# Hyena mixer: per-channel convolution bias folded into the generated filters, with the matching load, store and scratch traffic removed

A Trainium2 kernel in Tile, reviewed for correctness before it was run.

## The reference

~~~python
import math
import jax, jax.numpy as jnp
from jax import lax
import numpy as np
D_MODEL = 1024
BATCH = 1
SEQ = 512
DEPTH = 2
GRID_W = 64
CTX_LEN = 256
N_MIXERS = 2
FF_HIDDEN = 2816
RW_HEAD = 64
RW_HEADS = D_MODEL // RW_HEAD
DECAY_LORA = 64
AAA_LORA = 64
GATE_LORA = 160
HY_N_FILT = 2
HY_BANDS = 16
HY_EMB = 2 * HY_BANDS + 1
HY_HID = 64
HY_FAST_DECAY = 0.3
HY_SLOW_DECAY = 1.5
HY_TARGET = 1e-2
NORM_EPS = 1e-6
GN_EPS = 64e-5
N_RWKV = (DEPTH + N_MIXERS - 1) // N_MIXERS
N_HYENA = DEPTH // N_MIXERS
kernel_name = 'hybrid_rwkv7_hyena_diffusion_block'
F32 = jnp.float32
def _rmsnorm(x, g):
    x32 = x.astype(F32)
    y = x32 * lax.rsqrt(jnp.mean(x32 * x32, axis=-1, keepdims=True) + NORM_EPS) * g.astype(F32)
    return y.astype(x.dtype)
def _pre(x, g, shift, scale):
    return _rmsnorm(x, g) * (1 + scale) + shift
def _swiglu(h, w_gu, w_down):
    gate, up = jnp.split(h @ w_gu, 2, axis=-1)
    return (jax.nn.silu(gate) * up) @ w_down
def _grid_shift(h):
    B, T, D = h.shape
    rows = T // GRID_W
    q = D // 4
    g = jnp.pad(h.reshape(B, rows, GRID_W, D), ((0, 0), (1, 1), (1, 1), (0, 0)))
    out = jnp.concatenate([g[:, 1:-1, :-2, :q], g[:, 1:-1, 2:, q:2 * q],
                           g[:, :-2, 1:-1, 2 * q:3 * q], g[:, 2:, 1:-1, 3 * q:]], axis=-1)
    return out.reshape(B, T, D)
def _seq_shift(h):
    q = h.shape[-1] // 4
    p = jnp.pad(h, ((0, 0), (1, 1), (0, 0)))
    prev, nxt = p[:, :-2], p[:, 2:]
    return jnp.concatenate([prev[..., :q], nxt[..., q:2 * q], prev[..., 2 * q:3 * q], nxt[..., 3 * q:]], axis=-1)
def _both(a):
    return jnp.stack([a, jnp.flip(a, axis=1)])
def _fb(a):
    return jnp.stack([a[0], jnp.flip(a[1], axis=1)])
def _wkv_scan(S0, w, k, v, kk, ka, r=None):
    tm = lambda a: jnp.moveaxis(a, 2, 0)
    xs = (tm(w), tm(k), tm(v), tm(kk), tm(ka)) + (() if r is None else (tm(r),))
    def step(S, inp):
        w_t, k_t, v_t, kk_t, ka_t = inp[:5]
        sa = jnp.einsum('dbhvk,dbhk->dbhv', S, kk_t)
        S = S * w_t[..., None, :] - sa[..., None] * ka_t[..., None, :] + v_t[..., None] * k_t[..., None, :]
        if r is None:
            return S, None
        return S, jnp.einsum('dbhvk,dbhk->dbhv', S, inp[5])
    S, y = lax.scan(step, S0, xs)
    return S, (None if y is None else jnp.moveaxis(y, 0, 2))
def _rwkv7_sequence(h, shifted, S0, p, with_out):
    (mix, w_rkv, w_o, w0, w1, w2, a0, a1, a2, g1, g2, k_k, k_a, r_k, ln_g, ln_b) = p
    B, T, D = h.shape
    heads = lambda a: a.reshape(a.shape[:-1] + (RW_HEADS, RW_HEAD)).astype(F32)
    xm = h[None] + (shifted - h)[None] * mix[:, None, None, :]
    xr, xw, xk, xv, xa, xg = xm
    k = xk @ w_rkv[1]
    vh = heads(xv @ w_rkv[2])
    w_pre = w0[:, None, None, :] + jnp.einsum('nbtr,nrd->nbtd', jnp.tanh(jnp.einsum('btd,ndr->nbtr', xw, w1)), w2)
    decay = jnp.exp(-jnp.exp(-jax.nn.softplus(-w_pre.astype(F32)) - 0.5))
    a = jax.nn.sigmoid((a0[:, None, None, :] + jnp.einsum('nbtr,nrd->nbtd', jnp.einsum('btd,ndr->nbtr', xa, a1), a2)).astype(F32))
    ah = heads(a)
    kk = heads(k * k_k)
    kk = kk / jnp.maximum(jnp.sqrt(jnp.sum(kk * kk, axis=-1, keepdims=True)), 1e-12)
    k_dir = heads(k)[None] * (1 + (ah - 1) * heads(k_a))
    ka = kk[None] * ah
    rh = heads(xr @ w_rkv[0]) if with_out else None
    S, y = _wkv_scan(S0, _fb(heads(decay)), _fb(k_dir), _both(vh), _both(kk), _fb(ka),
                     None if rh is None else _both(rh))
    if not with_out:
        return None, S
    y = y[0] + jnp.flip(y[1], axis=1)
    mu = jnp.mean(y, axis=-1, keepdims=True)
    var = jnp.mean(jnp.square(y - mu), axis=-1, keepdims=True)
    y = (y - mu) * lax.rsqrt(var + GN_EPS) * heads(ln_g) + heads(ln_b)
    k_bonus = 0.5 * (k_dir[0] + k_dir[1])
    y = y + jnp.sum(rh * k_bonus * r_k.astype(F32), axis=-1, keepdims=True) * vh
    g = jax.nn.sigmoid(xg @ g1) @ g2
    return (y.reshape(B, T, D).astype(h.dtype) * g) @ w_o, S
def _conv3(u, w, b):
    up = jnp.pad(u, ((0, 0), (1, 1), (0, 0)))
    return up[:, :-2] * w[0] + up[:, 1:-1] * w[1] + up[:, 2:] * w[2] + b
def _hyena_filters(L, f_w1, f_b1, f_freq, f_w2, f_b2, f_w3, deltas):
    f32 = lambda a: a.astype(F32)
    t = jnp.linspace(0.0, 1.0, L, dtype=F32)[:, None]
    ang = (2 * math.pi / L) * jnp.arange(L, dtype=F32)[:, None] * jnp.linspace(1e-4, HY_BANDS - 1, HY_BANDS, dtype=F32)[None]
    z = jnp.concatenate([t, jnp.cos(ang), -jnp.sin(ang)], axis=-1)
    hid = jnp.sin(f32(f_freq[0]) * (z @ f32(f_w1) + f32(f_b1)))
    hid = jnp.sin(f32(f_freq[1]) * (hid @ f32(f_w2) + f32(f_b2)))
    filt = (hid @ f32(f_w3)).reshape(L, HY_N_FILT, -1)
    return filt * jnp.exp(-t[:, :, None] * jnp.abs(f32(deltas)))
def _fftconv(u, filt, bias):
    L = u.shape[1]
    n = 2 * L
    y = jnp.fft.irfft(jnp.fft.rfft(u, n=n, axis=1) * jnp.fft.rfft(filt, n=n, axis=0)[None], n=n, axis=1)[:, :L]
    return y + u * bias.astype(F32)
def _hyena_sequence(h, p):
    (w_in, conv_w, conv_b, f_w1, f_b1, f_freq, f_w2, f_b2, f_w3, deltas, bias, w_out) = p
    L = h.shape[1]
    u = _conv3(h @ w_in, conv_w, conv_b).astype(F32)
    x1, x2, v = jnp.split(u, 3, axis=-1)
    filt = _hyena_filters(L, f_w1, f_b1, f_freq, f_w2, f_b2, f_w3, deltas)
    z = x1 * _fftconv(v, filt[:, 0], bias[0])
    z = x2 * _fftconv(z, filt[:, 1], bias[1])
    return z.astype(h.dtype) @ w_out
def setup_inputs(seed: int = 0) -> dict:
    key = jax.random.key(seed)
    ks = iter(jax.random.split(key, 64))
    nrm = lambda shape, s: jax.random.normal(next(ks), shape, F32) * s
    uni = lambda shape, lo, hi: jax.random.uniform(next(ks), shape, F32, lo, hi)
    D, F, NR, NH = D_MODEL, FF_HIDDEN, N_RWKV, N_HYENA
    max_decay = math.log(HY_TARGET) / HY_FAST_DECAY
    min_decay = math.log(HY_TARGET) / HY_SLOW_DECAY
    deltas = jnp.broadcast_to(jnp.linspace(min_decay, max_decay, D, dtype=F32), (NH, HY_N_FILT, D)) + nrm((NH, HY_N_FILT, D), 0.05)
    return {
        'x': nrm((BATCH, SEQ, D), 1.0),
        'c': nrm((BATCH, D), 1.0),
        'ctx': nrm((BATCH, CTX_LEN, D), 1.0),
        'c_ctx': nrm((D,), 1.0),
        'mod_w': nrm((DEPTH, D, 9 * D), 0.5 * D ** -0.5),
        'mod_b': nrm((DEPTH, 9 * D), 0.02),
        'norm_g': 1.0 + nrm((DEPTH, 3, D), 0.02),
        'ffn_w_gu': nrm((DEPTH, 2, D, 2 * F), D ** -0.5),
        'ffn_w_down': nrm((DEPTH, 2, F, D), F ** -0.5),
        'rw_mix': uni((NR, 6, D), 0.0, 1.0),
        'rw_w_rkv': nrm((NR, 3, D, D), D ** -0.5),
        'rw_w_o': nrm((NR, D, D), D ** -0.5),
        'rw_w0': uni((NR, 2, D), -6.5, -1.0),
        'rw_w1': nrm((NR, 2, D, DECAY_LORA), D ** -0.5),
        'rw_w2': nrm((NR, 2, DECAY_LORA, D), 0.5 * DECAY_LORA ** -0.5),
        'rw_a0': nrm((NR, 2, D), 0.1),
        'rw_a1': nrm((NR, 2, D, AAA_LORA), D ** -0.5),
        'rw_a2': nrm((NR, 2, AAA_LORA, D), 0.5 * AAA_LORA ** -0.5),
        'rw_g1': nrm((NR, D, GATE_LORA), D ** -0.5),
        'rw_g2': nrm((NR, GATE_LORA, D), GATE_LORA ** -0.5),
        'rw_k_k': 0.85 + nrm((NR, D), 0.02),
        'rw_k_a': 1.0 + nrm((NR, D), 0.02),
        'rw_r_k': nrm((NR, RW_HEADS, RW_HEAD), 0.1),
        'rw_ln_g': 1.0 + nrm((NR, D), 0.02),
        'rw_ln_b': nrm((NR, D), 0.02),
        'hy_w_in': nrm((NH, D, 3 * D), D ** -0.5),
        'hy_conv_w': nrm((NH, 3, 3 * D), 3 ** -0.5),
        'hy_conv_b': nrm((NH, 3 * D), 0.02),
        'hy_f_w1': nrm((NH, HY_EMB, HY_HID), HY_EMB ** -0.5),
        'hy_f_b1': nrm((NH, HY_HID), 0.1),
        'hy_f_freq': 1.0 + nrm((NH, 2, HY_HID), 0.02),
        'hy_f_w2': nrm((NH, HY_HID, HY_HID), HY_HID ** -0.5),
        'hy_f_b2': nrm((NH, HY_HID), 0.1),
        'hy_f_w3': nrm((NH, HY_HID, HY_N_FILT * D), 0.003),
        'hy_deltas': deltas,
        'hy_bias': nrm((NH, HY_N_FILT, D), 0.1),
        'hy_w_out': nrm((NH, D, D), D ** -0.5),
        'final_g': 1.0 + nrm((D,), 0.02),
    }
def reference(x, c, ctx, c_ctx, mod_w, mod_b, norm_g, ffn_w_gu, ffn_w_down,
              rw_mix, rw_w_rkv, rw_w_o, rw_w0, rw_w1, rw_w2, rw_a0, rw_a1, rw_a2, rw_g1, rw_g2,
              rw_k_k, rw_k_a, rw_r_k, rw_ln_g, rw_ln_b,
              hy_w_in, hy_conv_w, hy_conv_b, hy_f_w1, hy_f_b1, hy_f_freq, hy_f_w2, hy_f_b2, hy_f_w3,
              hy_deltas, hy_bias, hy_w_out, final_g):
    B = x.shape[0]
    rw = (rw_mix, rw_w_rkv, rw_w_o, rw_w0, rw_w1, rw_w2, rw_a0, rw_a1, rw_a2, rw_g1, rw_g2,
          rw_k_k, rw_k_a, rw_r_k, rw_ln_g, rw_ln_b)
    hy = (hy_w_in, hy_conv_w, hy_conv_b, hy_f_w1, hy_f_b1, hy_f_freq, hy_f_w2, hy_f_b2, hy_f_w3,
          hy_deltas, hy_bias, hy_w_out)
    last_rec = ((DEPTH - 1) // N_MIXERS) * N_MIXERS
    xl, xc = x, ctx
    for i in range(DEPTH):
        ctx_live, ctx_full = i <= last_rec, i < last_rec
        ml = [m[:, None, :] for m in jnp.split(jax.nn.silu(c) @ mod_w[i] + mod_b[i], 9, axis=-1)]
        mc = jnp.split(jax.nn.silu(c_ctx) @ mod_w[i] + mod_b[i], 9) if ctx_live else None
        xl = xl + 0.5 * ml[2] * _swiglu(_pre(xl, norm_g[i, 0], ml[0], ml[1]), ffn_w_gu[i, 0], ffn_w_down[i, 0])
        if ctx_live:
            xc = xc + 0.5 * mc[2] * _swiglu(_pre(xc, norm_g[i, 0], mc[0], mc[1]), ffn_w_gu[i, 0], ffn_w_down[i, 0])
        hl = _pre(xl, norm_g[i, 1], ml[3], ml[4])
        hc = _pre(xc, norm_g[i, 1], mc[3], mc[4]) if ctx_live else None
        j = i // N_MIXERS
        if i % N_MIXERS == 0:
            p = tuple(a[j] for a in rw)
            S0 = jnp.zeros((2, B, RW_HEADS, RW_HEAD, RW_HEAD), F32)
            yc, S_ctx = _rwkv7_sequence(hc, _seq_shift(hc), S0, p, ctx_full)
            yl, _ = _rwkv7_sequence(hl, _grid_shift(hl), S_ctx, p, True)
        else:
            p = tuple(a[j] for a in hy)
            yl = _hyena_sequence(hl, p)
            yc = _hyena_sequence(hc, p) if ctx_full else None
        xl = xl + ml[5] * yl
        if ctx_full:
            xc = xc + mc[5] * yc
            xc = xc + 0.5 * mc[8] * _swiglu(_pre(xc, norm_g[i, 2], mc[6], mc[7]), ffn_w_gu[i, 1], ffn_w_down[i, 1])
        xl = xl + 0.5 * ml[8] * _swiglu(_pre(xl, norm_g[i, 2], ml[6], ml[7]), ffn_w_gu[i, 1], ffn_w_down[i, 1])
    return _rmsnorm(xl, final_g)
_first_inputs = setup_inputs
def setup_inputs(seed=0):
    import zlib
    import numpy as np
    out = dict(_first_inputs(seed))
    spreads = {}
    factors = {'norm_g': 6.502,
     'rw_w1': 38.732,
     'rw_w2': 38.203,
     'rw_a0': 8.0,
     'rw_k_k': 200.0,
     'rw_k_a': 8.0,
     'rw_ln_g': 200.0,
     'rw_ln_b': 200.0,
     'hy_w_in': 5.912,
     'hy_conv_w': 6.42,
     'hy_conv_b': 200.0,
     'hy_f_w1': 8.0,
     'hy_f_b1': 8.0,
     'hy_f_freq': 8.0,
     'hy_f_w2': 7.179,
     'hy_f_b2': 8.0,
     'hy_f_w3': 7.433,
     'hy_deltas': 8.0,
     'hy_bias': 8.0,
     'hy_w_out': 6.175,
     'final_g': 19.947,
     'ctx': 8.0,
     'c_ctx': 8.0,
     'rw_w0': 4.526}
    for name, (base, spread) in spreads.items():
        noise = np.random.default_rng([zlib.crc32(name.encode()), seed]).standard_normal(out[name].shape)
        drawn = base * np.exp(spread * noise) if base else spread * noise
        out[name] = __import__('jax').numpy.asarray(drawn.astype(out[name].dtype))
    for name, factor in factors.items():
        out[name] = (out[name] * factor).astype(out[name].dtype)
    return out
_drawn_inputs = setup_inputs
def setup_inputs(seed=0):
    import zlib
    import numpy as np
    out = dict(_drawn_inputs(seed))
    spreads = {}
    factors = {'rw_k_k': 5.633, 'rw_ln_g': 3.742, 'rw_ln_b': 3.847, 'final_g': 2.704}
    for name, (base, spread) in spreads.items():
        noise = np.random.default_rng([zlib.crc32(name.encode()), seed]).standard_normal(out[name].shape)
        drawn = base * np.exp(spread * noise) if base else spread * noise
        out[name] = __import__('jax').numpy.asarray(drawn.astype(out[name].dtype))
    for name, factor in factors.items():
        out[name] = (out[name] * factor).astype(out[name].dtype)
    return out
~~~

## The kernel before

This version passed the check below.

Parts that the change does not touch are left out, as marked.

~~~python
import math
from contextlib import ExitStack
import numpy as np
import concourse.bass as bass
import concourse.tile as tile
from concourse import mybir
F32 = mybir.dt.float32
F32R = mybir.dt.float32r
I32 = mybir.dt.int32
AF = mybir.ActivationFunctionType
ALU = mybir.AluOpType
AX = mybir.AxisListType
PSUM = bass.MemoryType.PSUM
DRAM = bass.MemoryType.DRAM
P = 128
D = 1024
DT = D // P
F = 2816
FT = F // P
TL = 512
TC = 256
TA = TL + TC
NP = 4
RING = 10
RKT = 15
NG = 1
GEND = 36
LA = 11
LDA = 1
SVB = 5
KLB = 2
ET = mybir.EngineType
MS = {ET.PE, ET.DVE}
NPREP = 1.3
MXP = 2
MK = {ET.DVE, ET.Activation}
MKN = (2, 2, 2, 2, 0, 3, 3, 2)
MKO = 5
KW = 5
PQ = 3
WPOOL = True
PB = 2
BF16 = mybir.dt.bfloat16
NVEC = 2
NL = 0
ML = {ET.PE, ET.DVE, ET.Pool}
NZ = 4
NLD = 2
FIRST = {"AG", "KK", "Bc", "L", "Dl"}
NBG = (1, 1, 2)
READY = {39: (4, 5), 43: (3, 6), 47: (7,)}
ZB = 8
THIRD = (2, 3, 6, 7, 9, 10, 12, 13)
HFS = 2
HSK = 3
NI = ((3, 3, 3), (2, 2, 3), (3, 3, 3), (3, 3, 3))
IO, UQ, O1, O2 = 6, 3, 1, 0
NC = TA // 64
LAT = (0, TL, "l")
CTX = (TL, TC, "c")
HALVES = [(0, TL // 2, "l"), (TL // 2, TL // 2, "l")]
_PV = (
# ... lines 63 to 70 left out
    + ["hb0", "hb1"]
)
PVI = {n: i * DT for i, n in enumerate(_PV)}
NPV = len(_PV) * DT
def pv_vectors(I):
# ... lines 76 to 83 left out
    for d in range(2):
        v[f"w0{d}"] = I["rw_w0"][0, d]
        v[f"a0{d}"] = I["rw_a0"][0, d]
        v[f"hb{d}"] = I["hy_bias"][0, d]
    for n in ("k_k", "k_a", "ln_g", "ln_b"):
        v[n] = I["rw_" + n][0]
    v["r_k"] = I["rw_r_k"][0].reshape(-1)
    for q in range(3):
        for j in range(3):
# ... lines 93 to 95 left out
CST = {}
def shape_constants():
# ... lines 98 to 102 left out
    for m in range(DT):
        sel[r, m, 2 * m + r // 64] = 1.0
    parts["sel16"] = sel.reshape(P, P)
    sc = np.ones((P, 6, 65))
    sc[:, :, 0] = 0.0
    parts["scan"] = sc.reshape(P, 390)
    parts["rows"] = r[:, None] // 32 == np.arange(4)
    parts["sgn"] = (1.0 - 2.0 * (r % 2)).reshape(P, 1)
    j = 2 * np.arange(16)[None, :, None] + (r // 16 % 2)[:, None, None]
    parts["id32"] = (np.arange(32)[None, None, :] == j).reshape(P, 512)
    o = 0
    for n, a in parts.items():
        CST[n] = (o, a.shape[1])
        o += a.shape[1]
    CST["all"] = (0, o)
    cst = np.concatenate([a.astype(np.float32) for a in parts.values()], axis=1)
    selT = np.zeros((48, DT, P), np.float32)
    for m in range(DT):
        for o in (0, 32):
            selT[o + 2 * m + r // 64, m, r] = 1.0
    return cst, selT.reshape(48, D)
shape_constants()
def hyena_constants():
    L = TL
    t = np.linspace(0.0, 1.0, L, dtype=np.float32)
    band = np.linspace(1e-4, 15, 16, dtype=np.float32)
    ang = (np.float32(2 * math.pi / L) * np.arange(L, dtype=np.float32)[:, None] * band[None]).astype(np.float32)
    z = np.concatenate([t[:, None], np.cos(ang), -np.sin(ang)], axis=1).astype(np.float32)
    negt = -t.reshape(4, P).T
    n = np.arange(256)
    f = np.arange(257)[:, None]
    cm, sm = np.cos(2 * np.pi * f * n / 512), -np.sin(2 * np.pi * f * n / 512)
    fd = np.concatenate([cm[:256], cm[256:257], sm[1:256]])
    w = np.where(f[:256] == 0, 1.0, 2.0) / 512
    idi = w * sm[:256]
    idi[0] = np.cos(np.pi * n) / 512
    idf = np.concatenate([w * cm[:256], idi])
    return z.T, negt, fd.T.astype(np.float32), idf.astype(np.float32)
def host_arrays(I):
    I = {k: np.asarray(v) for k, v in I.items()}
    A = {}
    A["xT"] = I["x"][0].T
    A["ctxT"] = I["ctx"][0].T
    v = pv_vectors(I)
    A["pv"] = np.concatenate([v[n].reshape(DT, P).T for n in _PV], axis=1)
    A["mod_w"] = I["mod_w"][0, :, : 2 * D]
    A["mod_wt"] = I["mod_w"].transpose(0, 2, 1)
    A["cv"] = np.stack([I["c"][0], I["c_ctx"]])
    A["wgu"] = I["ffn_w_gu"].reshape(4, D, 2 * F)
    A["wd"] = I["ffn_w_down"].reshape(4, F, D)
    A["wrkv"] = I["rw_w_rkv"][0]
    A["wo"] = I["rw_w_o"][0]
    A["lng"] = I["rw_ln_g"]
    A["w1"] = np.concatenate([I["rw_w1"][0, 0], I["rw_w1"][0, 1]], axis=1)
    A["a1"] = np.concatenate([I["rw_a1"][0, 0], I["rw_a1"][0, 1]], axis=1)
    wa2 = np.concatenate([I["rw_w2"][0], I["rw_a2"][0]]).reshape(4, 64, DT, P).transpose(2, 1, 0, 3)
    A["wa2"] = np.concatenate([wa2, wa2], axis=1)
    A["g1"] = I["rw_g1"][0]
    A["g2"] = I["rw_g2"][0]
    A["win"] = I["hy_w_in"][0]
    A["wout"] = I["hy_w_out"][0]
    A["fw1"] = I["hy_f_w1"][0]
    A["fw2"] = I["hy_f_w2"][0]
    A["fw3"] = I["hy_f_w3"][0]
    A["fsm"] = np.stack(
        [I["hy_f_b1"][0], I["hy_f_freq"][0, 0], I["hy_f_b2"][0], I["hy_f_freq"][0, 1]], axis=1
    )
    A["delt"] = I["hy_deltas"][0].reshape(1, 2 * D)
    A["cst"], A["selT"] = shape_constants()
    A["selq"] = np.concatenate([A["selT"][4 * q : 4 * q + 32, q * 256 : q * 256 + 256] for q in range(4)])
    A["zT"], A["negt"], A["fdt"], A["idf"] = hyena_constants()
    A = {k: np.ascontiguousarray(a) for k, a in A.items()}
    for a in A.values():
        assert a.dtype == np.float32
    return A
class Norm:
# ... lines 179 to 181 left out
    def tile(self, tag, shape, h, bufs=1):
        return self.K.gnp.tile(shape, F32, tag=f"{tag}{h}", name=self.K.nm(tag), bufs=bufs)
    def sq(self, h, m):
# ... lines 185 to 187 left out
        if self.acc[h] is None:
            self.acc[h] = self.tile("nacc", [P, w], h)[:, :w]
            nc.scalar.activation(self.acc[h], src, AF.Square)
        else:
            q = self.tile("nsq", [P, max(w for _, w, _ in self.segs)], "", 2)[:, :w]
            nc.scalar.activation(q, src, AF.Square)
            nc.vector.tensor_add(self.acc[h], self.acc[h], q)
    def stat(self, h):
# ... lines 196 to 200 left out
        for j in range(nt):
            nc.tensor.matmul(pt[:, j : j + 1], self.acc[h][:, j * P : (j + 1) * P], self.K.ones, start=True, stop=True)
        v, y, t = (self.tile(n, [P, nt], h) for n in ("nv", "ny", "nt"))
        nc.vector.tensor_scalar(v, pt, 1.0 / D, 1e-6, ALU.mult, ALU.add)
        self.K.rsqrt_into(y, t, v)
        self.y[h] = y
    def bcast(self, h):
# ... lines 208 to 212 left out
        for j in range(w // P):
            nc.tensor.matmul(
                pt[:, j * P : (j + 1) * P], self.y[h][:, j : j + 1].to_broadcast([P, P]), self.K.ident, start=True, stop=True
            )
        self.pb[h] = self.tile("nacc", [P, w], h)[:, :w]
# ... lines 218 to 224 left out
    def parts(self, pool, h, m, hi, lo):
# ... lines 226 to 228 left out
        t = pool.tile([P, 512], F32, tag="nx", name=self.K.nm("nx"))[:, :w]
        self.scaled(h, m, t, gain)
        nc.scalar.activation(hi[:, o : o + w], t, AF.Identity, bias=shift[:, m : m + 1])
        nc.vector.scalar_tensor_tensor(
            lo[:, o : o + w], t, shift[:, m : m + 1], hi[:, o : o + w].bitcast(F32), ALU.add, ALU.subtract
        )
    def shifted(self, h, m, t):
        gain, shift = (v[:, m : m + 1] for v in self.mod(h))
        self.K.nc.scalar.activation(t, t, AF.Identity, scale=gain, bias=shift)
class K:
    def __init__(self, tc, A, ctx):
# ... lines 240 to 244 left out
        self.dram = ctx.enter_context(tc.tile_pool(name="scratch", bufs=1, space=DRAM))
        self.bg = []
        self.uid = 0
    def pool(self, name, bufs, ctx=None):
        return (ctx or self.ctx).enter_context(self.tc.tile_pool(name=name, bufs=bufs))
    def psum(self, cx, bufs=8):
        self.psp = cx.enter_context(self.tc.tile_pool(name="psum", bufs=bufs, space=PSUM))
# ... lines 252 to 262 left out
    def ps(self, w=512):
        return self.psp.tile([P, 512], F32, tag="ps", name=self.nm("ps"))[:, :w]
    def const(self, name, shape, dt=F32):
        return self.cp.tile(shape, dt, tag=name, name=name)
    def consts(self):
        nc, A = self.nc, self.A
        self.pvt = self.const("pv", [P, NPV])
        nc.sync.dma_start(self.pvt, A["pv"])
        self.cst = self.const("cst", [P, CST["all"][1]])
        nc.sync.dma_start(self.cst, A["cst"])
# ... lines 273 to 278 left out
        for j, n in enumerate(("c", "cctx")):
            nc.scalar.activation(self.cs[:, :, j], self.pv(n), AF.Silu)
    def c(self, n):
        o, w = CST[n]
        return self.cst[:, o : o + w]
    def pv(self, n):
        return self.pvt[:, PVI[n] : PVI[n] + DT]
    def mod(self, who, i, k):
# ... lines 287 to 291 left out
    def mod_finish(self, who, i, k):
        nc = self.nc
        s, r = divmod(k, 3)
        if r == 1:
            nc.vector.scalar_tensor_tensor(
                self.der_slot(who, i, s, 0), self.mod(who, i, k), 1.0, self.pv(f"ng{i}{s}"), ALU.add, ALU.mult
            )
        elif r == 2:
# ... lines 300 to 307 left out
    def mod_place(self, cols, who, i, k):
        self.nc.vector.tensor_add(self.mod(who, i, k), cols, self.pv(f"modb{i}{k}"))
        self.mod_finish(who, i, k)
    def mod_raw(self, src, held=None):
        raw = self.modp.tile([P, D], F32, tag="mraw", name=self.nm("mraw"), bufs=self.nmod)
        if held is not None:
            self.nc.gpsimd.tensor_copy(raw[:, :1], held)
        self.nc.sync.dma_start(raw, src)
        return raw
    def mod_pe(self, i, k, whos=("l", "c")):
# ... lines 318 to 327 left out
        row = self.modp.tile([2, D], F32, tag="mrow", name=self.nm("mrow"))
# ... lines 329 to 335 left out
    def mod_rows(self, whos):
        nc = self.nc
        self.rows = {}
        for w in whos:
            t = self.rows[w] = self.modp.tile([P, D], F32, tag=f"mc{w}", name=self.nm("mc"))
            nc.gpsimd.tensor_copy(t[:, :1], self.begun)
            nc.sync.dma_start(t, self.A["cv"][("l", "c").index(w) : ("l", "c").index(w) + 1].to_broadcast([P, D]))
            nc.scalar.activation(t, t, AF.Silu)
    def mod_dve(self, i, k, whos):
        nc = self.nc
        cols = {w: self.modp.tile([P, DT], F32, tag=f"mcol{w}", name=self.nm("mcol")) for w in whos}
        for m in range(DT):
            o = k * D + m * P
            raw = self.mod_raw(self.A["mod_wt"][i, o : o + P], self.begun)
            for j, w in enumerate(whos):
                dst = raw
                if j < len(whos) - 1:
                    dst = self.modp.tile([P, D], F32, tag="mprod", name=self.nm("mprod"))
                nc.vector.tensor_tensor_reduce(
                    dst, raw, self.rows[w], 1.0, 0.0, ALU.mult, ALU.add, accum_out=cols[w][:, m : m + 1]
                )
            if m < DT - 1:
# ... lines 358 to 381 left out
    def wfetch(self, n):
        while self.wplan and len(self.wq) < n:
            src, k, cols, rows = self.wplan.pop(0)
            raw = self.rawp.tile([P, 2048], F32, tag="raw", name=self.nm("raw"))[:rows, : k * cols]
# ... lines 386 to 388 left out
    def wload(self):
# ... lines 390 to 392 left out
        for a in range(0, n, nk):
            b = min(nk, n - a)
            hi = self.splp.tile([P, 1024], F32R, tag="whi", name=self.nm("whi"))[:rows, : b * cols]
            lo = self.splp.tile([P, 1024], F32R, tag="wlo", name=self.nm("wlo"))[:rows, : b * cols]
# ... lines 397 to 408 left out
    def split(self, hi, lo, src, pool=False):
        self.nc.scalar.copy(hi, src)
        (self.nc.gpsimd if pool else self.nc.vector).tensor_tensor(lo, src, hi.bitcast(F32), ALU.subtract)
    def rsqrt(self, pool, v, shape, bufs=None, tags=("rsy", "rst")):
        nc = self.nc
        y = pool.tile(shape, F32, tag=tags[0], name=self.nm("rsy"), bufs=bufs)
        t = pool.tile(shape, F32, tag=tags[1], name=self.nm("rst"), bufs=bufs)
        self.rsqrt_into(y, t, v)
        return y
    def rsqrt_into(self, y, t, v):
        nc = self.nc
        nc.vector.tensor_scalar(y.bitcast(I32), v.bitcast(I32), 1, None, ALU.logical_shift_right)
        nc.vector.tensor_scalar(y.bitcast(I32), y.bitcast(I32), -1, 0x5F3759DF, ALU.mult, ALU.add)
        for _ in range(3):
            nc.vector.tensor_tensor(t, y, y, ALU.mult)
            nc.vector.scalar_tensor_tensor(t, t, -0.5, v, ALU.mult, ALU.mult)
            nc.vector.scalar_tensor_tensor(y, t, 1.5, y, ALU.add, ALU.mult)
    def tail(self, n, xh, xl, post, nxt, later=None, mid=None):
        W = {}
# ... lines 428 to 457 left out
    def head(self, pool, tp, nrm, W):
        hh, hl = ([pool.tile([P, W], F32R, tag=f"{n}{m}", name=self.nm(n)) for m in range(DT)] for n in ("hh", "hl"))
# ... lines 460 to 486 left out
    def ffn(self, X, segs, i, s, f, parts, nrm, nxt, first=None):
        nc, tc = self.nc, self.tc
        W = sum(w for _, w, _ in segs)
        with ExitStack() as cx:
# ... lines 491 to 515 left out
            def glu(pg, pu, a, b, o, w):
                sg = tp.tile([P, 512], F32, tag="sg", name=self.nm("sg"))[:, :w]
# ... lines 518 to 522 left out
            for n in parts:
                dh, dl = [], []
                for jp in range(j0, j0 + n, 2):
                    wg = self.wload()
                    wu = self.wload()
                    ab = [
                        [dp.tile([P, W], F32R, tag="d" + x, name=self.nm("d" + x), bufs=nb) for x in "hl"] for _ in range(2)
# ... lines 530 to 570 left out
    def scratch(self, name, shape):
        return self.dram.tile(shape, F32, tag=name, name=name)
# ... lines 573 to 583 left out
    def head_rows(self, pool, tag, ri, n, nt, pad):
        nc = self.nc
        out = pool.tile([48, nt * P], F32R, tag=tag, name=self.nm(tag), bufs=1)
# ... lines 587 to 599 left out
    def rwkv_proj(self, X, nrm, xclose):
        nc = self.nc
        A = self.A
        for m in range(DT):
            nc.sync.dma_start(self.S_x[m], X[m][:, :TL])
        with ExitStack() as cx:
            self.psq = cx.enter_context(self.tc.tile_pool(name="psq", bufs=PQ, space=PSUM))
# ... lines 607 to 610 left out
            raw = self.rawp.tile([P, 2048], F32, tag="raw", name=self.nm("raw"))[:48, :D]
# ... lines 612 to 618 left out
            h = [hp.tile([P, TA], F32, tag=f"h{m}", name=self.nm("h")) for m in range(DT)]
            self.sps = lambda w: self.psq.tile([P, 512], F32, tag="pq", name=self.nm("pq"))[:, :w]
            omix = hp.tile([P, 6 * DT], F32, tag="omix", name="omix")
# ... lines 622 to 653 left out
            def mix(j, W, pool):
                for m in range(DT):
                    t = pool.tile([P, TA], F32, tag="xm", name=self.nm("xm"))[:, :W]
                    mix_part(t, j, m, True, W > TL)
                    yield m, t
            def mixed(j, W):
                xh, xl = [], []
                for m, t in mix(j, W, ep):
                    a = xp.tile([P, TA], F32R, tag="xh", name=self.nm("xh"))[:, :W]
                    b = xp.tile([P, TA], F32R, tag="xl", name=self.nm("xl"))[:, :W]
# ... lines 664 to 687 left out
            def first(wh, wl, ccs):
# ... lines 689 to 691 left out
                for q, (o, w, _) in enumerate(both):
# ... lines 693 to 695 left out
                    def mix_(m):
                        ts[m] = ep.tile([P, TA], F32, tag="ev", name=self.nm("xf"), bufs=3)
# ... lines 698 to 723 left out
            def evac(pts, segs, tag, func=AF.Copy, rows=P, scale=1.0):
                t = ep.tile([P, TA], F32, tag="ev", name=self.nm(tag), bufs=3)[:rows]
# ... lines 726 to 728 left out
            def lora(xs, func, stack):
# ... lines 730 to 738 left out
                lo = ep.tile([P, TA], F32, tag="ev", name=self.nm("llo"), bufs=3)
                t2 = ep.tile([P, TA], F32, tag="ev", name=self.nm("ll2"), bufs=3)
# ... lines 741 to 746 left out
            xh, xl = (
                [xp.tile([P, TA], F32R, tag="x" + n, name=self.nm("x" + n)) for _ in range(DT)] for n in "hl"
# ... lines 749 to 752 left out
            for m, pts in prod(D, xh, xl, both, first):
# ... lines 754 to 769 left out
                sq = ep.tile([P, TA], F32, tag="ev", name=self.nm("sq"), bufs=3)
# ... lines 771 to 775 left out
            kn = self.midp.tile([P, 3, 96], F32, tag="kn", name="kn")
# ... lines 777 to 782 left out
            pad = ep.tile([P, TA], F32, tag="ev", name=self.nm("pad"), bufs=3)
# ... lines 784 to 799 left out
            for m, pts in prod(D, xh, xl, both):
# ... lines 801 to 809 left out
                vt = ep.tile([P, TA], F32, tag="ev", name=self.nm("vt"), bufs=3)
# ... lines 811 to 829 left out
    def rwkv_prep(self, bp):
        nc = self.nc
        cE = 0.5 * math.exp(-0.5)
        W = TA // 2
# ... lines 834 to 836 left out
        def ps(w):
            return self.psq.tile([P, 512], F32, tag="pq", name=self.nm("pq"))[:, :w]
        def T(tag, w=W, bufs=2):
            return bp.tile([P, W], F32, tag=tag, name=self.nm(tag), bufs=bufs)[:, :w]
        def lora2(m):
            raw = bp.tile([P, 4, P], F32, tag="l2r", name=self.nm("l2r"), bufs=1)
            hi = bp.tile([P, 4, P], F32R, tag="l2h", name=self.nm("l2h"), bufs=1)
            lo = bp.tile([P, 4, P], F32R, tag="l2l", name=self.nm("l2l"), bufs=1)
# ... lines 845 to 849 left out
        def front(s):
# ... lines 851 to 867 left out
            for d in range(2):
                q = bp.tile([P, nch, 65], F32, tag=f"q{d}", name=self.nm("q"))
# ... lines 870 to 884 left out
        def middle(s):
# ... lines 886 to 892 left out
            for d in range(2):
# ... lines 894 to 901 left out
                Ep = bp.tile([P, nch, 65], F32, tag="Ep", name=self.nm("Ep"), bufs=1)
# ... lines 903 to 907 left out
                if d == 0:
                    EA, ER, EK = Em[:, :, 0:64], Em[:, :nl, 1:65], Ep[:, :, 1:65]
                else:
                    EA, ER, EK = Ep[:, :, 1:65], Ep[:, :nl, 0:64], Em[:, :, 0:64]
                AR = bp.tile([P, nch, 2, 64], F32, tag="AR", name=self.nm("AR"), bufs=2)
# ... lines 913 to 918 left out
                KD = bp.tile([P, nch, 2, 64], F32, tag="KD", name=self.nm("KD"), bufs=2)
# ... lines 920 to 932 left out
        def back(s):
            m, wl, o = s["m"], s["wl"], s["o"]
            pt = ps(wl)
            rks = bp.tile([P, P], F32, tag="rks", name=self.nm("rks"), bufs=1)
# ... lines 937 to 958 left out
    def rwkv_scan(self, cx, po):
# ... lines 960 to 962 left out
        ysum = po.tile([P, DT, TL], F32, tag="ysum", name="ysum")
        selg = po.tile([P, 256], F32, tag="selg", name="selg")
        def T(shape, tag, bufs=1):
            return pools[tag not in FIRST].tile(shape, F32, tag=tag, name=self.nm(tag), bufs=bufs)
# ... lines 967 to 978 left out
        M = len(lines[0])
        def load(i):
# ... lines 981 to 985 left out
            AG = T([P, 2, 2, NP, 2, 64], "AG", RING)
            KK = T([P, 2, NP, 2, 64], "KK", 2)
# ... lines 988 to 1017 left out
        def keys(t, g, ci):
# ... lines 1019 to 1022 left out
            KT = t.setdefault("KT", {})[g, ci] = T([P, NP, 2, 64], "KT", 2)
# ... lines 1024 to 1035 left out
        def stage_a(t, g, ci, lead):
# ... lines 1037 to 1049 left out
            else:
                sc = self.psc.tile([P, NP, 2, 2, 64], F32, tag="sc", name=self.nm("sc"))
# ... lines 1052 to 1071 left out
        def lanes2(t):
            L = T([P, 32, 32], "L", 2)
# ... lines 1074 to 1146 left out
        def off2(t):
            lrs, hrs, lc, hc = halves(t["d"])
            XTc = t["XT"].rearrange("p c a t -> p (c a) t")
            NX = t["NX"]
# ... lines 1151 to 1156 left out
        S = {}
        pss, psy = ([self.pst.tile([P, 2, NP, 64], F32, tag=f"{n}{d}", name=f"{n}{d}", bufs=1) for d in range(2)] for n in ("pss", "psy"))
        def carry(t, g, ci):
            d, ch = t["d"], t["chs"][ci]
            SV = t["v"][g, ci]
# ... lines 1162 to 1172 left out
        def rhs(t, g, ci):
# ... lines 1174 to 1178 left out
            R = t["R"] = T([P, NP, 64], f"RHS{t['d']}", 1)
# ... lines 1180 to 1185 left out
        def solve(t, g, ci):
            SV, R = t["v"][g, ci], t["R"]
# ... lines 1188 to 1219 left out
        def gate():
            rows = (P, 32)
            raw = lambda: po.tile([P, 512], F32, tag="gr", name=self.nm("gr"))
            part = lambda tag, bufs: po.tile([P, 512], F32R, tag=tag, name=self.nm("gh"), bufs=bufs)
# ... lines 1224 to 1233 left out
            for m in range(DT):
# ... lines 1235 to 1237 left out
                wh, wl = (po.tile([P, 2 * P], F32R, tag="g" + x, name=self.nm("gw")) for x in "hl")
# ... lines 1239 to 1257 left out
        def post(chs, wp, tg):
# ... lines 1259 to 1261 left out
            w = lambda tag, bufs=1: wp.tile([P, DT, 64], F32, tag=tag + tg, name=self.nm(tag), bufs=bufs)
            def loads(c):
                v, bn, gt = w("pv"), w("psq", bufs=2), w("pg")
                for dst, src in ((v, self.S_v), (bn, self.S_b), (gt, self.S_g)):
                    nc.sync.dma_start(dst, src[:, :, c].rearrange("m p t -> p m t"))
                nc.gpsimd.tensor_tensor(v, v, bn, ALU.mult)
                nc.gpsimd.tensor_tensor(v, v, self.pv("ln_b").unsqueeze(2).to_broadcast([P, DT, 64]), ALU.add)
                return v, gt
            first = loads(cs[0])
            sqs = []
            for j, y in enumerate(ys):
                pt = self.ps()
                nc.tensor.matmul(pt, bo64, y, start=True, stop=True)
                yield
                nc.vector.tensor_sub(y, y, pt.rearrange("p (m t) -> p m t", m=DT))
# ... lines 1277 to 1289 left out
            v, ri, t = (v[:, x * P : x * P + n * 64] for x in range(3))
            nc.vector.tensor_scalar(v, vp, 1.0 / 64, 64e-5, ALU.mult, ALU.add)
            self.rsqrt_into(ri, t, v)
            yield
            rq = w("psq", bufs=2).rearrange("p m t -> p (m t)")[:, : n * 256].rearrange("p (j q t) -> p j q t", j=n, q=4)
            for j in range(n):
                nc.gpsimd.tensor_tensor(
                    rq[:, j], ri[:, j * 64 : j * 64 + 64].unsqueeze(1).to_broadcast([P, 4, 64]),
                    self.c("rows").unsqueeze(2).to_broadcast([P, 4, 64]), ALU.mult,
# ... lines 1299 to 1301 left out
            for j, y in enumerate(ys):
                v, gt = first if j == 0 else loads(cs[j])
                pt = self.ps()
                for i in range(2):
                    nc.tensor.matmul(
                        pt[:, i * 256 : i * 256 + 256], selg[:, i * P : (i + 1) * P], rq[:, j].rearrange("p q t -> p (q t)"),
                        start=True, stop=True,
                    )
                yield
# ... lines 1311 to 1334 left out
        N = len(blocks)
# ... lines 1336 to 1338 left out
        def scores(lead):
            x = next(nxt, None)
            if x is not None:
                count[0] += 1
                while count[1] < 2 * N and 2 * count[1] < count[0] + LDA:
                    load(count[1])
                    count[1] += 1
                stage_a(*x, lead)
# ... lines 1347 to 1351 left out
        while count[1] < NLD:
            load(count[1])
            count[1] += 1
        yield
# ... lines 1356 to 1359 left out
        for n in range(-LA, 4 * M + 5):
            if n == NL:
                yield
            if n == 0:
                nc.sync.dma_start(selg, self.A["selq"])
                lng = ysum[:, 0, :256]
                for q in range(4):
                    nc.sync.dma_start(lng[q * 32 : q * 32 + 32], self.A["lng"][:, q * 256 : q * 256 + 256].to_broadcast([32, 256]))
                nc.gpsimd.tensor_tensor(selg, selg, lng, ALU.mult)
            p, x = item(n - 1), item(n)
            inv = block(n + IO)
# ... lines 1371 to 1423 left out
        drain(bg)
        left = sorted(set(range(8)) - {ch for chs in READY.values() for ch in chs}, reverse=True)
        yield ysum, lambda wp: skew([post((ch,), wp, str(ch)) for ch in left], 2)
    def rwkv_out(self, X, w, nxt, ysum, post):
        nc = self.nc
        with ExitStack() as cx:
# ... lines 1430 to 1434 left out
            yh, yl = ([yp.tile([P, TL], F32R, tag=f"y{n}{m}", name=f"y{n}{m}") for m in range(DT)] for n in "hl")
# ... lines 1436 to 1446 left out
            def post(m, pt, o, w, h=None):
                nc.vector.scalar_tensor_tensor(
                    X[m][:, o : o + w], pt, self.gate("l", 0, 1)[:, m : m + 1], X[m][:, o : o + w], ALU.mult, ALU.add
                )
            def mid(m):
# ... lines 1452 to 1458 left out
    def rwkv(self, X, nrm, xclose, newX):
        nc = self.nc
        with ExitStack() as cx:
            self.rwkv_scratch()
            mp = self.midp = self.pool("mid", 1, cx)
            self.rk32 = mp.tile([P, DT], F32, tag="rk32", name="rk32")
            nc.vector.tensor_scalar(self.rk32, self.pv("r_k"), 32.0, None, ALU.mult)
            self.omka = mp.tile([P, DT], F32, tag="omka", name="omka")
            nc.vector.tensor_scalar(self.omka, self.pv("k_a"), -0.5, 1.0, ALU.mult, ALU.add)
            self.hka = mp.tile([P, DT], F32, tag="hka", name="hka")
            nc.vector.tensor_scalar(self.hka, self.pv("k_a"), 0.5, None, ALU.mult)
            self.hkk = mp.tile([P, DT], F32, tag="hkk", name="hkk")
            nc.vector.tensor_scalar(self.hkk, self.pv("k_k"), 0.5, None, ALU.mult)
            self.hw0 = mp.tile([P, 2, DT], F32, tag="hw0", name="hw0")
            self.ha0 = mp.tile([P, 2, DT], F32, tag="ha0", name="ha0")
            for d in range(2):
                nc.vector.tensor_scalar(self.hw0[:, d], self.pv(f"w0{d}"), 0.5, None, ALU.mult)
                nc.vector.tensor_scalar(self.ha0[:, d], self.pv(f"a0{d}"), 0.5, None, ALU.mult)
            self.PC = mp.tile([P, DT, 2, NC], F32, tag="PC", name="PC")
            with ExitStack() as c2:
                mp = self.midp = self.pool("mid2", 1, c2)
                self.midw, self.mida = (
                    [mp.tile([P, TA], F32R, tag=f"{n}{d}", name=f"{n}{d}") for d in range(2)] for n in ("mw", "ma")
                )
                self.selT = mp.tile([48, D], F32R, tag="selT", name="selT")
                self.rwkv_proj(X, nrm, xclose)
            po = self.pool("post", 1, cx)
            with ExitStack() as c2:
                self.pst = c2.enter_context(self.tc.tile_pool(name="pstate", bufs=1, space=PSUM))
                self.psc = c2.enter_context(self.tc.tile_pool(name="pscore", bufs=1, space=PSUM))
# ... lines 1489 to 1495 left out
            X = newX()
# ... lines 1497 to 1500 left out
    def hyena_filters(self, fd, sp, mkwp, ps):
        nc = self.nc
        A = self.A
        TWO_PI = 2 * math.pi
# ... lines 1505 to 1507 left out
        MAGIC = 1.5 * 2**23
        LIM = float(np.nextafter(np.float32(math.pi), np.float32(0)))
        def load(n, shape):
            t = sp.tile(shape, F32, tag=n, name=n)
            nc.sync.dma_start(t, A[n])
            return t
        zT, fw1, fw2, fsm = load("zT", [33, TL]), load("fw1", [33, 64]), load("fw2", [64, 64]), load("fsm", [64, 4])
        fw3, negt = load("fw3", [64, 2 * D]), load("negt", [P, 4])
        delt = sp.tile([P, 2 * D], F32, tag="delt", name="delt")
        nc.sync.dma_start(delt, A["delt"].to_broadcast([P, 2 * D]))
        nc.scalar.activation(delt, delt, AF.Abs)
        def sine(pt, j, tag):
            a = sp.tile([64, TL], F32, tag=tag, name=tag)
            k = sp.tile([64, TL], F32, tag="sink", name=self.nm("sink"))
            nc.vector.tensor_scalar(a, pt[:64], fsm[:, 2 * j : 2 * j + 1], fsm[:, 2 * j + 1 : 2 * j + 2], ALU.add, ALU.mult)
            nc.vector.tensor_scalar(k, a, 1.0 / TWO_PI, None, ALU.mult)
            nc.vector.tensor_scalar(k, k, MAGIC, None, ALU.add)
            nc.vector.tensor_scalar(k, k, -MAGIC, None, ALU.add)
            for cc in (c1, c2, c3):
                nc.vector.scalar_tensor_tensor(a, k, -cc, a, ALU.mult, ALU.add)
            nc.vector.tensor_scalar(a, a, LIM, -LIM, ALU.min, ALU.max)
            nc.scalar.activation(a, a, AF.Sin)
            return a
        pt = ps()
        nc.tensor.matmul(pt[:64], fw1, zT, start=True, stop=True)
        h1 = sine(pt, 0, "hid1")
        yield
        pt = ps()
        nc.tensor.matmul(pt[:64], fw2, h1, start=True, stop=True)
        h2 = sine(pt, 1, "hid2")
        yield
        wp = mkwp()
        for n in range(2):
            for hf in range(2):
                co = n * D + hf * 512
                fh, fl = [], []
                for tt in range(4):
                    pt = ps()
                    nc.tensor.matmul(pt, h2[:, tt * P : (tt + 1) * P], fw3[:, co : co + 512], start=True, stop=True)
                    e = wp.tile([P, 512], F32, tag="e", name=self.nm("e"), bufs=2)
                    nc.scalar.activation(e, delt[:, co : co + 512], AF.Exp, scale=negt[:, tt : tt + 1])
                    nc.vector.tensor_mul(e, e, pt)
                    a = wp.tile([P, 512], F32R, tag=f"fh{tt}", name=self.nm("fh"))
                    b = wp.tile([P, 512], F32R, tag=f"fl{tt}", name=self.nm("fl"))
# ... lines 1552 to 1556 left out
                for q in range(2):
                    G = wp.tile([P, 6, 512], F32, tag="G", name=self.nm("G"))
                    for bl in range(2):
                        for im in range(2):
# ... lines 1561 to 1568 left out
                            else:
                                nc.vector.scalar_tensor_tensor(
                                    dst, G[:, 2 * im, :] if not (q == 0 and im) else g0i, self.c("sgn"), pt, ALU.mult, ALU.add
                                )
                            if q == 0 and im and bl == 0:
                                g0i = wp.tile([P, 512], F32, tag="g0i", name=self.nm("g0i"))
                                nc.scalar.copy(g0i, pt)
                        if q == 0:
                            nc.gpsimd.tensor_scalar(G[:, 3 * bl + 1, :], G[:, 3 * bl, :], 1.0, None, ALU.mult)
                            nc.vector.tensor_copy(G[0:1, 3 * bl + 1, :], G[0:1, 3 * bl + 2, :])
                            nc.vector.memset(G[0:1, 3 * bl + 2, :], 0.0)
                        yield
                    S = self.S_G[n][hf][q]
# ... lines 1582 to 1586 left out
    def load_split(self, pool, name, src, n, cols):
        nc = self.nc
        raw = self.rawp.tile([P, 2048], F32, tag="raw", name=self.nm("raw"))[:, : n * cols].rearrange("p (a c) -> p a c", a=n)
        nc.sync.dma_start(raw, src.rearrange("(a p) c -> p a c", p=P))
        hi = pool.tile([P, n, cols], F32R, tag=name + "h", name=name + "h")
        lo = pool.tile([P, n, cols], F32R, tag=name + "l", name=name + "l")
        self.split(hi, lo, raw)
        return hi, lo
    def hyena(self, X, nrm, xclose, newX):
        nc = self.nc
        A = self.A
        S_u = self.scratch("S_u", [3 * DT, P, TL])
        S_z = self.scratch("S_z", [DT, P, TL])
        self.S_G = [
            [[self.scratch(f"S_G{n}{h}{q}", [P, 6 - 2 * q, 512]) for q in range(2)] for h in range(2)] for n in range(2)
        ]
        for m in range(DT):
            nc.sync.dma_start(self.S_x[m], X[m])
        qs = (2, 0, 1)
        with ExitStack() as cx:
# ... lines 1607 to 1616 left out
            def pair(pool):
                return [pool.tile([P, 4, 512], F32R, tag="vt" + "hl"[j], name=self.nm("vt")) for j in range(2)]
            def token_major(m, u, vt):
# ... lines 1620 to 1622 left out
                c = slice((m % 4) * P, (m % 4 + 1) * P)
                pv = pt.rearrange("p (a c) -> p a c", a=4)
                nc.scalar.copy(vt[0][:, :, c], pv)
                nc.vector.tensor_sub(vt[1][:, :, c], pv, vt[0][:, :, c].bitcast(F32))
            vts = {}
            with ExitStack() as c1:
                psq = c1.enter_context(self.tc.tile_pool(name="psf", bufs=4, space=PSUM))
                self.psum(c1, 4)
                up = self.pool("yu", 3, c1)
                sp = self.pool("hfs", 1, c1)
                filt = self.hyena_filters(
                    fd, sp, lambda: self.pool("hfw", 1, c1), lambda: psq.tile([P, 512], F32, tag="pf", name=self.nm("pf"))
# ... lines 1635 to 1637 left out
                def conv3(q, m, pt, pool=up, bufs=None):
                    u = pool.tile([P, TL], F32, tag="u", name=self.nm("u"), bufs=bufs)
                    cw = [self.pv(f"cw{j}{q}")[:, m : m + 1] for j in range(3)]
                    nc.scalar.activation(u, pt, AF.Identity, bias=self.pv(f"cb{q}")[:, m : m + 1], scale=cw[1])
                    nc.vector.scalar_tensor_tensor(u[:, 1:], pt[:, : TL - 1], cw[0], u[:, 1:], ALU.mult, ALU.add)
                    nc.vector.scalar_tensor_tensor(u[:, : TL - 1], pt[:, 1:], cw[2], u[:, : TL - 1], ALU.mult, ALU.add)
                    nc.sync.dma_start(S_u[q * DT + m], u)
                    return u
# ... lines 1646 to 1676 left out
            gp = self.pool("yg", 1, c1)
            tp = self.pool("yt", 2, c1)
            def last():
                for mp in range(0, DT, 2):
                    wh, wl = self.wload()
                    for mm in range(2):
                        c = slice(mm * P, (mm + 1) * P)
                        pt = self.ps()
                        for k in range(DT):
                            self.mm3(pt, wh[k][:, c], wl[k][:, c], hh[k], hl[k], k == 0, k == DT - 1)
                        conv3(qs[2], mp + mm, pt, tp, 1)
                        yield
            def spectra(n, hf, vt, Z):
                for q in range(2):
                    G = gp.tile([P, 6 - 2 * q, 512], F32, tag=f"G{q}", name=self.nm("G"))
                    nc.sync.dma_start(G, self.S_G[n][hf][q])
                    V = {}
# ... lines 1694 to 1710 left out
                    for (bl, im), ts in terms.items():
                        acc = tp.tile([P, 512], F32, tag="za", name=self.nm("za"))
                        for j, (vk, gk, sg) in enumerate(ts):
                            if j == 0:
                                nc.vector.tensor_mul(acc, V[vk], G[:, gk, :])
                            else:
                                t = tp.tile([P, 512], F32, tag="zt", name=self.nm("zt"))
                                nc.vector.tensor_mul(t, V[vk], G[:, gk, :])
                                nc.gpsimd.tensor_tensor(acc, acc, t, ALU.add if sg > 0 else ALU.subtract)
                        a = zp.tile([P, 512], F32R, tag="zh", name=self.nm("zh"))
                        b = zp.tile([P, 512], F32R, tag="zl", name=self.nm("zl"))
# ... lines 1722 to 1724 left out
            def inverse(n, hf, Z, mm):
# ... lines 1726 to 1733 left out
                z = tp.tile([P, TL], F32, tag="gv", name=self.nm("gv"))
                nc.sync.dma_start(z, S_u[2 * DT + m] if n == 0 else S_z[m])
                x = tp.tile([P, TL], F32, tag="gx", name=self.nm("gx"))
                nc.sync.dma_start(x, S_u[n * DT + m])
                nc.vector.scalar_tensor_tensor(z, z, self.pv(f"hb{n}")[:, m : m + 1], pt, ALU.mult, ALU.add)
                nc.vector.tensor_mul(z, z, x)
                return m, z
            def conv(n, hf):
                Z = {}
# ... lines 1743 to 1745 left out
                for mm in range(4):
                    m, z = inverse(n, hf, Z, mm)
                    if n == 0:
                        nc.sync.dma_start(S_z[m], z)
# ... lines 1750 to 1770 left out
            X = []
            nxt = Norm(self, X, 1, 2, HALVES)
            def post(m, pt, o, w, h):
                nc.vector.scalar_tensor_tensor(
                    X[m][:, o : o + w], pt, self.gate("l", 1, 1)[:, m : m + 1], X[m][:, o : o + w], ALU.mult, ALU.add
                )
            def later():
# ... lines 1778 to 1787 left out
    def final(self, nrm, out):
        with ExitStack() as cx:
            self.psum(cx)
            tp = self.pool("fn", 4, cx)
            for h, (o, w, _) in enumerate(nrm.segs):
                nrm.stat(h)
                nrm.bcast(h)
                for m in range(0, DT, 2):
                    t = tp.tile([P, 2, w], F32, tag="ft", name=self.nm("ft"))
                    for j in range(2):
                        nrm.scaled(h, m + j, t[:, j], self.pv("fg"))
                    self.nc.sync.dma_start(out[m * P : (m + 2) * P, o : o + w].rearrange("(a p) t -> p a t", p=P), t)
def build(tc, A, out):
    with ExitStack() as ctx:
# ... lines 1802 to 1805 left out
        xp = xs.enter_context(tc.tile_pool(name="x0", bufs=1, side="right"))
        X = [xp.tile([P, TA], F32, tag=f"x{m}", name=f"x0{m}") for m in range(DT)]
        box = {"st": xs}
        def open_norm():
            k.gnp = box["st"].enter_context(tc.tile_pool(name="norm", bufs=1, side="right"))
# ... lines 1811 to 1839 left out
        def new_x(tag):
            st = ExitStack()
            p = st.enter_context(tc.tile_pool(name=tag, bufs=1, side="right"))
            return st, lambda: [p.tile([P, TL], F32, tag=f"x{m}", name=f"{tag}{m}") for m in range(DT)]
# ... lines 1844 to 1859 left out
_OUT = (D, TL)
def kernel(**inputs):
# ... lines 1862 to 1865 left out
    args = {n: nc.dram_tensor(f"in_{n}", a.shape, F32, kind="ExternalInput").ap() for n, a in arrays.items()}
    out = nc.dram_tensor("out_0", _OUT, F32, kind="ExternalOutput").ap()
    with tile.TileContext(nc, schedule_with_timeline_sim=True) as tc:
        build(tc, args, out)
    r = _run(nc, [{f"in_{n}": a for n, a in arrays.items()}], core_ids=[0])
    return np.ascontiguousarray(r.results[0]["out_0"].T)[None]
~~~

## The change

The reference adds `u * bias` to each long convolution, which equals adding the bias to tap 0 of the filter. The change appends the bias as a 65th row of `fw3` and gives the hidden activations a 65th row that is 1 at t = 0 and 0 elsewhere, so the filter matmul produces the biased filter directly. The inverse step then needs only the gate operand and the PSUM result. The DRAM copies of `v` and of the first stage's `z`, the `gv` tile and the `hb` columns all go away.

~~~diff
--- before.py
+++ after.py
@@ -67,9 +67,8 @@
     + [f"mix{j}" for j in range(6)]
     + ["w00", "w01", "a00", "a01", "k_k", "k_a", "r_k", "ln_g", "ln_b"]
     + [f"cw{j}{q}" for j in range(3) for q in range(3)]
     + [f"cb{q}" for q in range(3)]
-    + ["hb0", "hb1"]
 )
 PVI = {n: i * DT for i, n in enumerate(_PV)}
 NPV = len(_PV) * DT
 def pv_vectors(I):
@@ -83,9 +82,8 @@
         v[f"mix{j}"] = I["rw_mix"][0, j]
     for d in range(2):
         v[f"w0{d}"] = I["rw_w0"][0, d]
         v[f"a0{d}"] = I["rw_a0"][0, d]
-        v[f"hb{d}"] = I["hy_bias"][0, d]
     for n in ("k_k", "k_a", "ln_g", "ln_b"):
         v[n] = I["rw_" + n][0]
     v["r_k"] = I["rw_r_k"][0].reshape(-1)
     for q in range(3):
@@ -162,9 +160,9 @@
     A["win"] = I["hy_w_in"][0]
     A["wout"] = I["hy_w_out"][0]
     A["fw1"] = I["hy_f_w1"][0]
     A["fw2"] = I["hy_f_w2"][0]
-    A["fw3"] = I["hy_f_w3"][0]
+    A["fw3"] = np.concatenate([I["hy_f_w3"][0], I["hy_bias"][0].reshape(1, 2 * D)])
     A["fsm"] = np.stack(
         [I["hy_f_b1"][0], I["hy_f_freq"][0, 0], I["hy_f_b2"][0], I["hy_f_freq"][0, 1]], axis=1
     )
     A["delt"] = I["hy_deltas"][0].reshape(1, 2 * D)
@@ -1511,14 +1509,15 @@
             t = sp.tile(shape, F32, tag=n, name=n)
             nc.sync.dma_start(t, A[n])
             return t
         zT, fw1, fw2, fsm = load("zT", [33, TL]), load("fw1", [33, 64]), load("fw2", [64, 64]), load("fsm", [64, 4])
-        fw3, negt = load("fw3", [64, 2 * D]), load("negt", [P, 4])
+        fw3, negt = load("fw3", [65, 2 * D]), load("negt", [P, 4])
         delt = sp.tile([P, 2 * D], F32, tag="delt", name="delt")
         nc.sync.dma_start(delt, A["delt"].to_broadcast([P, 2 * D]))
         nc.scalar.activation(delt, delt, AF.Abs)
         def sine(pt, j, tag):
-            a = sp.tile([64, TL], F32, tag=tag, name=tag)
+            t = sp.tile([65, TL], F32, tag=tag, name=tag)
+            a = t[:64]
             k = sp.tile([64, TL], F32, tag="sink", name=self.nm("sink"))
             nc.vector.tensor_scalar(a, pt[:64], fsm[:, 2 * j : 2 * j + 1], fsm[:, 2 * j + 1 : 2 * j + 2], ALU.add, ALU.mult)
             nc.vector.tensor_scalar(k, a, 1.0 / TWO_PI, None, ALU.mult)
             nc.vector.tensor_scalar(k, k, MAGIC, None, ALU.add)
@@ -1526,16 +1525,18 @@
             for cc in (c1, c2, c3):
                 nc.vector.scalar_tensor_tensor(a, k, -cc, a, ALU.mult, ALU.add)
             nc.vector.tensor_scalar(a, a, LIM, -LIM, ALU.min, ALU.max)
             nc.scalar.activation(a, a, AF.Sin)
-            return a
+            return t
         pt = ps()
         nc.tensor.matmul(pt[:64], fw1, zT, start=True, stop=True)
         h1 = sine(pt, 0, "hid1")
         yield
         pt = ps()
-        nc.tensor.matmul(pt[:64], fw2, h1, start=True, stop=True)
+        nc.tensor.matmul(pt[:64], fw2, h1[:64], start=True, stop=True)
         h2 = sine(pt, 1, "hid2")
+        nc.gpsimd.memset(h2[64:], 0.0)
+        nc.gpsimd.memset(h2[64:, :1], 1.0)
         yield
         wp = mkwp()
         for n in range(2):
             for hf in range(2):
@@ -1594,10 +1595,9 @@
         return hi, lo
     def hyena(self, X, nrm, xclose, newX):
         nc = self.nc
         A = self.A
-        S_u = self.scratch("S_u", [3 * DT, P, TL])
-        S_z = self.scratch("S_z", [DT, P, TL])
+        S_u = self.scratch("S_u", [2 * DT, P, TL])
         self.S_G = [
             [[self.scratch(f"S_G{n}{h}{q}", [P, 6 - 2 * q, 512]) for q in range(2)] for h in range(2)] for n in range(2)
         ]
         for m in range(DT):
@@ -1640,9 +1640,10 @@
                     cw = [self.pv(f"cw{j}{q}")[:, m : m + 1] for j in range(3)]
                     nc.scalar.activation(u, pt, AF.Identity, bias=self.pv(f"cb{q}")[:, m : m + 1], scale=cw[1])
                     nc.vector.scalar_tensor_tensor(u[:, 1:], pt[:, : TL - 1], cw[0], u[:, 1:], ALU.mult, ALU.add)
                     nc.vector.scalar_tensor_tensor(u[:, : TL - 1], pt[:, 1:], cw[2], u[:, : TL - 1], ALU.mult, ALU.add)
-                    nc.sync.dma_start(S_u[q * DT + m], u)
+                    if q < 2:
+                        nc.sync.dma_start(S_u[q * DT + m], u)
                     return u
                 late = []
                 for q in qs[:2]:
                     for mp in range(0, DT, 2):
@@ -1730,14 +1731,11 @@
                         zh, zl = Z[q, bl, im]
                         self.mm3(pt[:, bl * 256 : bl * 256 + 256], zh[:, c], zl[:, c], idf[0][:, j], idf[1][:, j],
                                  j == 0, j == 3)
                 m = hf * 4 + mm
-                z = tp.tile([P, TL], F32, tag="gv", name=self.nm("gv"))
-                nc.sync.dma_start(z, S_u[2 * DT + m] if n == 0 else S_z[m])
-                x = tp.tile([P, TL], F32, tag="gx", name=self.nm("gx"))
-                nc.sync.dma_start(x, S_u[n * DT + m])
-                nc.vector.scalar_tensor_tensor(z, z, self.pv(f"hb{n}")[:, m : m + 1], pt, ALU.mult, ALU.add)
-                nc.vector.tensor_mul(z, z, x)
+                z = tp.tile([P, TL], F32, tag="gx", name=self.nm("gx"))
+                nc.sync.dma_start(z, S_u[n * DT + m])
+                nc.vector.tensor_mul(z, z, pt)
                 return m, z
             def conv(n, hf):
                 Z = {}
                 yield from spectra(n, hf, vts[n, hf], Z)
@@ -1745,9 +1743,8 @@
                 prev = None
                 for mm in range(4):
                     m, z = inverse(n, hf, Z, mm)
                     if n == 0:
-                        nc.sync.dma_start(S_z[m], z)
                         if prev:
                             token_major(*prev)
                         prev = (m, z, out)
                     else:
~~~

## The check

The check is the build for the chip, then a run in the instruction-level simulator with its race detector on. The run must end, and the outputs must be finite and agree with the reference within bounds. The ways it can end:

A. it passes
B. a data race: two accesses to the same memory (SBUF, PSUM or DRAM) that nothing orders, a PSUM bank conflict among them
C. a semaphore race: a wait that different increments can meet, or an increment or clear that is not ordered with a wait and can change what the wait sees
D. deadlock or hang: instructions wait on each other for ever, whether the build finds the cycle, the simulator stops, or the run times out
E. NaN or inf turns up in an output or on the way
F. wrong values: finite, but they differ from the reference by more than the check allows
G. a read of memory that was never written or still holds another tile's data, or an access out of bounds
H. the build refuses the kernel: no space, an operand or instruction that the hardware rules do not allow, or a check of the builder such as low-precision accumulation
I. the chip stops the program with an error

## The review, before the run

**Algebra of the fold.** `fw3` row 64 is `hy_bias[0].reshape(1, 2 * D)`, with column `n*D + d`. That is the order `co = n * D + hf * 512` uses. The bias passes through the decay `e = exp(delt * negt)`. At t = 0 `negt` is -0.0, so the factor is exp(0) = 1 and the bias arrives unscaled. Everything after that shown is linear in the filter: DFT, `sgn` combination and Nyquist repacking.

The 512-point transform works on 256-sample blocks. Tap 0 of block 0 contributes `bias*v0` to output block 0. It contributes `bias*v1` to block 1 through V1·G0. The `sgn`-shifted copy of `bias*v0` lands in samples 256 to 511, which are not kept. No term is doubled or lost.

**Row 64 of `h2`.** `sine` writes only `t[:64]`. The matmul reads all 65 rows of `h2[:, tt * P : (tt + 1) * P]`. Row 64 is filled by `nc.gpsimd.memset(h2[64:], 0.0)` and then `nc.gpsimd.memset(h2[64:, :1], 1.0)`. Both come before the filter matmuls in program order, and Tile orders the WAW pair and the RAW into the PE. `hid1` keeps row 64 unwritten, but its only reader is `h1[:64]`. The memsets start at partition 64, target SBUF and touch no bytes that VectorE or ScalarE writes. No NaN source or race found.

**Matmul shape.** Stationary is [65, 128], moving is [65, 512], both fp32 from partition 0, and the output is one bank. K = 65 is within 128 rows. `matmul(pt[:64], fw2, h1[:64])` has 64 against 64.

**Host arrays.** The concatenation is [65, 2048] float32, matching `load("fw3", [65, 2 * D])`. `hb0`/`hb1` leave both `_PV` and `pv_vectors`. Offsets and `NPV` are derived from `_PV`, and the only visible use of `self.pv(f"hb{n}")` is deleted.

**`S_u` indexing.** With `qs = (2, 0, 1)`, `if q < 2` stores x1 (rows 0–7) and x2 (rows 8–15). The shape `[2 * DT, P, TL]` covers 16 rows. `S_u[n * DT + m]` reads x1 for n = 0 and x2 for n = 1. The row for v is no longer read, and v still reaches the DFT through `token_major`. `S_z` loses its only visible writer and reader together; the second stage takes z through `token_major(*prev)`.

**Slots.** z now uses tag `gx`, with two buffers from `tp`. In trip mm, z_mm is loaded while z_{mm-1} waits in `prev`. z_{mm-2} was consumed by `token_major` in trip mm-1, so two slots suffice. This is the old `gv` lifetime minus the `S_z` store, so no new slot cycle appears. The load reads rows stored earlier in program order, and the DRAM tile is tracked.

**Evacuation.** `nc.vector.tensor_mul(z, z, pt)` has one PSUM input and one SBUF input, the same form as the existing `tensor_mul(e, e, pt)`. Both column groups of `pt` finish before it.

**Space.** A 65-row tile costs the same bytes per partition as a 64-row tile. `tp` loses 2 × 2 KiB and `pvt` loses 16 columns. Nothing grows.

**Numerics, the place deserving the least trust.** The bias term used to be one exact-input fp32 multiply-add. It now runs through split-F32R DFT, spectral product and inverse. Bias is about 0.1 × 8 = 0.8. The filter's early taps are about 0.022 × sqrt(32) ≈ 0.13, over a few to some twenty effective taps. The convolution path therefore carries perhaps three times its former magnitude.

Its error is relative to the block's norm. The `mm3` products use hi and lo parts, as the projections elsewhere in the kernel do, so the error should stay near fp32 rounding. A moderate rise over a version that already passes should stay in bounds. The bound itself is not shown.

Remaining exposure is elided code that might still name `S_z` or `hb`, or a changed schedule.

A 90%, B 1%, C 0.5%, D 1.5%, E 0.5%, F 4%, G 1%, H 1.3%, I 0.2%

Forecast: A.

## The result

The version passed the check. It also gave the right result on a Trainium2 chip.

## Which parts matter

Each of these was run through the same check:

- the change without its part at lines 1530 to 1538 (from `return a`) of the kernel before: was refused by the build ("AssertionError: matmul contraction dimension (K) mismatch: lhsT has 64, rhs has 65 /   line 1864, in kernel: build(tc, args, out) /   line 1850, in build: X, nrm = k.hyena(X, nxt, box["st"].close, lambda: open_x("x2"))")
- the change without its part at lines 1598 to 1644 (from `S_u = self.scratch("S_u", [3 * DT, P, TL])`) of the kernel before: passed the check

## Why

The reference computes `y + u * bias`. Adding the bias to tap 0 of the filter gives the same result, provided the bias reaches tap 0 once, unscaled, and reaches no other tap.

**The impulse row.** `fw3` now has 65 rows, the last being `hy_bias`. The filter matmul contracts all rows of `h2[:, tt * P : (tt + 1) * P]`. `sine` writes only `a = t[:64]`. Row 64 comes from `nc.gpsimd.memset(h2[64:], 0.0)` followed by `nc.gpsimd.memset(h2[64:, :1], 1.0)`. Both stand before the matmuls in code order, and Tile derives the order of the two overlapping writes and of the matmul's read.

Time index 0 is column 0 of `h2`, so it lands on partition 0 of the `tt` = 0 product. There `negt` is minus zero, so the decay factor is exp(0). At every other time the row adds 0 times a finite bias.

Swapping the two memsets would erase the 1 and drop the bias, leaving finite wrong values. Omitting the zero memset would let columns 1 to 511 of row 64 be read unwritten. Both are not run.

**Row counts.** `sine` returns the whole 65-row tile, so the earlier matmul must take `h1[:64]` against the 64 rows of `fw2`. The run without the part from `return a` settles that the two sides must agree. `h2` then had 64 rows against the 65 of `fw3`, and the build stopped with "lhsT has 64, rhs has 65". That half of the fold cannot be dropped silently.

**The block transform.** A 512-sample sequence is cut into two blocks of 256. Tap 0 lies in G0, so it yields `bias*v0` in output block 0 and `bias*v1` in block 1. The `sgn` term adds G0 shifted by 256. Its tap 0 puts `bias*v0` into samples 256 to 511, which `idf`, with 256 columns, does not produce. The term is counted once. Keeping the old multiply by `hb` beside the fold would have counted it twice (not run).

**Scratch in DRAM.** `inverse` now reads only `S_u[n * DT + m]`, rows 0 to 15. `if q < 2` keeps the stores within those 16 rows. Shrinking `S_u` while still storing q = 2 would have addressed rows 16 to 23 (not run). The run that kept the larger `S_u`, `S_z` and the unconditional store passed, so this part saves space and a store and is not needed for correctness.

**Slots and PSUM.** `z` moves from tag `gv` to `gx`, each with the two slots of pool `yt`. With n = 0, `prev` holds one `z` while the next is loaded; the one before that was consumed in the previous trip. The depth available to `z` is therefore unchanged. `nc.vector.tensor_mul(z, z, pt)` has one PSUM input, within the limit of one that the Trainium skill's page "PSUM — Partial Sum Buffer" gives for VectorE.

**Numbers.** The bias product moves from one fp32 multiply-add into the transforms, which multiply hi and lo parts through `mm3`. The pass and the right result on the chip show that the added error is tolerable. No run shown gives the size of the error or the bound, so the remaining margin is not settled. Nor does any run isolate the two memsets.

## On a chip

This version also ran on a Trainium2 chip with the right result, so here the question is closed for the inputs used. The Trainium skill's page "ScalarE: Activation LUTs" says that exp is a spline, measured up to 165 ULP off, with zero inputs answered by a per-function constant. The unscaled bias relies on that constant for exp being 1, a value the page does not list.

## The review in hindsight

The forecast was right. Two steps decided it. One was following the bias through decay, block transform and `sgn` shift: "No term is doubled or lost." The other was asking who writes row 64 of `h2`, since `sine` fills only `t[:64]`, and answering with the two memsets in their order. The shape line "64 against 64" for `h1[:64]` checked the same kind of agreement that the build enforced when the part was left out.

The slot argument counted the path through `prev`, which is the n = 0 branch, and then compared with the old `gv` lifetime. That comparison covers both values of n: `gv` had two slots in `yt`, and `gx` has two as well, so the depth for `z` did not change.

The numerics paragraph estimated the growth of the convolution path at about three times and then leaned on "should stay in bounds". It said that the bound was not shown, so the gap was declared. The pass closes the question without supplying a margin.

## What to carry to other kernels

When an additive term is folded into a matmul as an extra contraction row, check that both operands gained the row, that every element of the new row is written before the read, and that other users of the widened tile slice it back. The build catches unequal row counts, as the run without that part showed. Check separately that the steps between the matmul and the place of the old addition turn the new term into just what that addition gave, with any scale in between, such as the decay here, equal to 1 for it, and that the old separate addition is gone.
